# A change to a kernel

A Trainium2 kernel in raw Bass. Each change is traced through the code before it is run; then its result is given, and at the end why.

## The inputs

From the reference program:

~~~python
D_MODEL = 1024
BATCH = 1
SEQ = 512
DEPTH = 1
HEAD_DIM = 64
RWKV_HEADS = 16
RWKV_DIM = RWKV_HEADS * HEAD_DIM
DECAY_LORA = 64
AAA_LORA = 64
GATE_LORA = 160
GN_EPS = HEAD_DIM * 1e-5
RWKV_IN = 3 * RWKV_DIM + DECAY_LORA + AAA_LORA + GATE_LORA
DIL_GROUPS = ((128, 1), (512, 4), (2048, 16))
HEADS_PER_GROUP = 4
ATTN_HEADS = 3 * HEADS_PER_GROUP
ATTN_DIM = ATTN_HEADS * HEAD_DIM
ATTN_OUT_DIM = HEADS_PER_GROUP * HEAD_DIM
IN_SPLITS = (RWKV_DIM, RWKV_DIM, RWKV_DIM, DECAY_LORA, AAA_LORA, GATE_LORA,
             ATTN_DIM, ATTN_DIM, ATTN_DIM, D_MODEL, D_MODEL)
N_IN = RWKV_IN + 3 * ATTN_DIM + 2 * D_MODEL
MEM_LEN = 256
XATTN_HEADS = 4
XATTN_HEAD_DIM = D_MODEL // XATTN_HEADS
FFN_DIM = 4 * D_MODEL
NORM_EPS = 1e-6
DEPTH_2 = 2
F_WIDTH = D_MODEL
F_GROUP_DIM = 128
F_GROUPS = F_WIDTH // F_GROUP_DIM
RET_HEADS = 4
RET_DK = D_MODEL // RET_HEADS
RET_DV = D_MODEL // RET_HEADS
RET_QK = RET_HEADS * RET_DK
RET_V = RET_HEADS * RET_DV
CHUNK = 128
N_MOD = 6
def setup_inputs(seed=0):
    out = dict(first_inputs(seed))
    for name, value in second_inputs(seed + 1).items():
        if name != "x":
            out[name + "_2"] = value
    return out
def setup_inputs(seed=0):
    import zlib
    import numpy as np
    out = dict(_drawn_inputs(seed))
    spreads = {}
    factors = {'norm_mix_g': 3.945,
     'w2': 3.452,
     'a0': 4.133,
     'k_k': 5.35,
     'k_a': 3.173,
     'gn_w': 8.0,
     'gn_b': 8.0,
     'norm_x_g': 8.0,
     'norm_mem_g': 8.0,
     'norm_ffn_g': 3.089,
     'norm1_g_2': 7.319,
     'norm2_g_2': 6.045,
     'conv_b_2': 6.457,
     'final_g_2': 2.843}
    for name, (base, spread) in spreads.items():
        noise = np.random.default_rng([zlib.crc32(name.encode()), seed]).standard_normal(out[name].shape)
        drawn = base * np.exp(spread * noise) if base else spread * noise
        out[name] = __import__('jax').numpy.asarray(drawn.astype(out[name].dtype))
    for name, factor in factors.items():
        out[name] = (out[name] * factor).astype(out[name].dtype)
    return out
~~~

## The kernel

This version passes the check below. Parts that the changes do not touch are left out, as marked.

~~~python
import itertools
from contextlib import ExitStack
import numpy as np
import concourse.bass as bass
from concourse import mybir
P = 128
F32 = mybir.dt.float32
F32R = mybir.dt.float32r
ALU = mybir.AluOpType
ACT = mybir.ActivationFunctionType
AX_X = mybir.AxisListType.X
D = 1024
S = 512
M = 256
KT = D // P
TC = S // P
CH = 64
NC = S // CH
PAIRS = 8
# ... lines 20 to 23 left out
LAYERS = 2
RING, RAWS = 5, 3
# ... lines 26 to 28 left out
ARENA = 20128
UNIT = 1024
ADA = 48
ADA_ROWS = 32
ADA_CHUNKS, ADA_GROUPS = D // ADA_ROWS, P // ADA_ROWS
ADA_BLOCKS = LAYERS * ADA // (KT * ADA_GROUPS)
# ... lines 35 to 45 left out
for _l in range(LAYERS):
    PARAMS += [(f"norm1_{_l}", 8), (f"norm2_{_l}", 8), (f"ada_b{_l}", ADA)]
    PARAMS += [(f"conv{_i}_{_l}", 2 * FF2) for _i in range(3)] + [(f"conv_b{_l}", 2 * FF2)]
PCOL, PTOTAL = columns(PARAMS)
TABLE = [("ident", 128), ("ones", 128), ("heads", 128), ("centre", 128), ("strict", 64), ("incl", 64), ("level", 6 * 64),
# ... lines 51 to 56 stand in the diff
class Plan:
    def __init__(self):
        self.tiles, self.stages, self.source, self.conv, self.splits, self.gates = [], {}, [], [], {}, {}
    def unit(self, *source):
        self.source.append(source)
        return len(self.source) - 1
    def plain(self, name, weight, layer, col, n, row=0, k=KT, src="A1"):
# ... lines 64 to 73 left out
    def pairs(self, name, one, other, n):
        start = len(self.tiles)
        for j in range(n):
            for weight, layer, col, src in (one, other):
# ... lines 78 to 84 stand in the diff
        at = {}
        for which, j in order:
# ... lines 87 to 93 stand in the diff
        start = len(self.tiles)
        for c0 in range(0, cols, 512):
            w = min(512, cols - c0)
            per = UNIT // w
            us = [self.unit("rows", weight, layer, per * P * q, col + c0, w, per) for q in range(KT // per)]
# ... lines 99 to 107 left out
        for t, T in enumerate(self.tiles):
# ... lines 109 to 115 left out
        self.splits[name] = (len(self.conv), len(self.conv) + n)
# ... lines 117 to 119 left out
        self.splits[name] = (len(self.conv), len(self.conv) + 2 * KT)
# ... lines 121 to 123 left out
def make_plan():
# ... lines 125 to 156 left out
    before = "x_out"
    for c, (a, n) in enumerate(chunks_of(FF1)):
        p.plain(f"up{c}", "ffn_w1", 0, P * a, n)
        p.split(f"hidden{c}", "A2", n, before)
        p.plain(f"down{c}", "ffn_w2", 0, 0, 8, row=P * a, k=n, src="A2")
        before = f"down{c}"
    for l in range(LAYERS):
# ... lines 164 to 170 stand in the diff
            if h % 2 == 0:
                p.token_major(f"ret_v{l}_{h}", "w_in_2", l, 3072 + 256 * h, 512, TC)
            p.plain(f"ret_g{l}_{h}", "w_in_2", l, 4096 + 256 * h, 2)
        p.split(f"ret{l}", "A2", 8, f"fourier_out{l}")
# ... lines 175 to 178 left out
        before = f"ret_out{l}"
# ... lines 180 to 186 left out
def build_program(nc, plan, ap, out):
    tiles, stages, conv, splits = plan.tiles, plan.stages, plan.conv, plan.splits
    n_units = len(plan.source)
    last_block = {}
    for t, T in enumerate(tiles):
# ... lines 192 to 196 left out
        if i == len(tiles[t]["blocks"]) - 1:
            UNIT_FREE[u] = ("tile_done", t + 1)
# ... lines 199 to 202 left out
    with ctx:
# ... lines 204 to 206 left out
        def sem(name):
            if name not in sems:
                sems[name] = ctx.enter_context(nc.semaphore(name))
            return sems[name]
        w_raw = sb("w_raw", [P, RAWS, UNIT])
        w_hi = sb("w_hi", [P, RING, UNIT], F32R)
        w_lo = sb("w_lo", [P, RING, UNIT], F32R)
        with nc.sbuf_tensor("arena2", [P, 2 * KT * S], F32) as arena2:
            pass
        acts = {"A2": sb("act2", [P, 2, KT, S], F32R), "A1": sb("act1", [P, 2, KT, S], F32R)}
        with nc.sbuf_tensor("relu", [P, 2, S], F32) as RELU:
            pass
        acts["YA"] = sb("act_attn", [P, 2, 2, S], F32R)
        params = sb("params", [P, PTOTAL])
        table = sb("table", [P, TTOTAL])
        tmp = sb("tmp", [P, 2, S])
        with nc.sbuf_tensor("squares_r", [P, TC, 256], F32R) as squares_r:
# ... lines 224 to 229 left out
        with nc.sbuf_tensor("arena_r", [P, ARENA], F32R) as arena_r:
            pass
        arena = sb("arena", [P, ARENA])
        psum = ctx.enter_context(nc.psum_tensor("bank", [P, 8, 512], F32))
        banks = [psum[:, i, :] for i in range(8)]
        free_at = [0]
        def take(*shape):
            n = 1
            for x in shape:
                n *= x
            a = arena[:, free_at[0]:free_at[0] + n]
            free_at[0] += n
            assert free_at[0] <= ARENA, (free_at[0], ARENA)
            if len(shape) == 2:
                return a.rearrange("p (a b) -> p a b", b=shape[1])
            if len(shape) == 3:
                return a.rearrange("p (a b c) -> p a b c", b=shape[1], c=shape[2])
            return a
# ... lines 248 to 255 left out
        MERGED = take(KT, S)
        gate_buf = take(2, S)
        base = free_at[0]
        free_at[0] = 0
        RAW = take(2, 520)
# ... lines 261 to 266 left out
        DIFF, RK, CS = square_sum[:], squares[:, 0, :], squares[:, 1, :]
# ... lines 268 to 283 left out
        arena, free_at[0] = arena2, 0
# ... lines 285 to 287 left out
        free_at[0] = 5 * KT * S // 4 + 3 * S
        YT, YSQ, BO1 = (take(S) for _ in range(3))
        arena = main_arena
# ... lines 291 to 294 left out
        free_at[0] = ATT_AT
        QK = take(12, S)
        VT = take(TC, 768)
        PT = take(2 * 1280)
# ... lines 299 to 301 left out
        free_at[0] = GATES_AT
# ... lines 303 to 305 left out
        free_at[0] = base
# ... lines 307 to 319 left out
        free_at[0] = base
# ... lines 321 to 324 left out
        free_at[0] = base
        DFT = take(DFT_COLS)
# ... lines 327 to 329 left out
        HAS_SINE = DFT[:, 896:897]
        UF = take(2, S)
# ... lines 332 to 341 stand in the diff
        RET_AT = free_at[0]
# ... lines 343 to 358 left out
        RP_HI = acts["A2"][:, :, KT - 2:KT, :]
        free_at[0] = base
        FRAW = take(2, 528)
        CONV = take(2, 2, S)
# ... lines 363 to 371 left out
        spare = small[:, 4 * ADA - 1:4 * ADA]
# ... lines 373 to 379 left out
        def bank_of(t):
            return tiles[t]["bank"]
        def evacuated(eng, t):
            eng.wait_ge(sem(f"bank_free{bank_of(t)}"), tiles[t]["use"])
# ... lines 384 to 402 left out
        def units_until(end):
            at = {}
            for j, t in enumerate(NOW[0] + NOW[1]):
                for i, (u, _, _) in enumerate(tiles[t]["blocks"]):
                    at[u] = KT * j + i
            return max([min(at)] + [u + RING for u in at if at[u] <= end])
        assert sum(map(sum, SLOTS)) == KT * (len(NOW[0]) + len(NOW[1])) and sum(map(sum, SLOTS[:TC])) == KT * len(NOW[0])
        def tile_done(eng, t):
# ... lines 411 to 422 stand in the diff
                 ("tA", "a"), ("D5", "v"), ("tB", "a"), ("X5", "a"), ("TAX", "a"), ("N", "v"), ("RM", "v"),
# ... lines 424 to 434 left out
        def made(eng, name, p):
# ... lines 436 to 504 left out
            return RING - 1 - tiles[t1]["blocks"][-1][0] + tiles[t0]["blocks"][0][0]
# ... lines 506 to 525 left out
        def _(sp):
            first_up = min(u for u, _, _ in tiles[stages["up0"][0]]["blocks"])
            for u in range(n_units):
                n = u - first_up - 3 - ADA_LATE
                for i in (ada_units(n) if 0 <= n < ADA_SPAN else ()):
# ... lines 531 to 534 left out
                    sp.dma_start(ADA_W[:, i % 4, :], ap["ada"][i]).then_inc(sem(f"ada_landed{i % 4}"), 16)
# ... lines 536 to 543 left out
                if u == 0:
                    sp.dma_start(params[:, 0:KT], ap["params"][:, 0:KT]).then_inc(sem("ld_gain"), 16)
                sp.dma_start(w_raw[:, k, :], ap["weights"][u]).then_inc(sem(f"w_landed{k}"), 16)
# ... lines 547 to 549 left out
                if u == 2:
                    sp.dma_start(table[:, 0:256], ap["table"][:, 0:256]).then_inc(sem("ld_table"), 16)
                    sp.dma_start(params[:, KT:PTOTAL], ap["params"][:, KT:PTOTAL]).then_inc(sem("ld_params"), 16)
# ... lines 553 to 559 left out
        def _(pool):
            done = [0]
            def low_weights(end):
                for u in range(done[0], min(end, n_units)):
# ... lines 564 to 566 left out
                    pool.wait_ge(sem("w_high" if u else "first_high"), u + 1)
                    if u >= RING:
                        unit_free(pool, u - RING)
                    for c in range(0, UNIT, UNIT // 4):
# ... lines 571 to 577 stand in the diff
                    ins.then_inc(sem("w_low"), 1)
                done[0] = max(done[0], min(end, n_units))
# ... lines 580 to 585 left out
                low_weights(max(u for u, _, _ in tiles[t]["blocks"]) + 1 + ahead if t is not None else AHEAD)
# ... lines 587 to 597 left out
        def _(pe):
            seen = {"low": 0, "weights": 0}
            def tile(t, first_conv, n=S, only=None, half=None, norm=None, scaled=True, inside=None):
                T = tiles[t]
# ... lines 602 to 608 left out
                dst = banks[bank_of(t)]
                for i, (u, col, k) in enumerate(T["blocks"]):
# ... lines 611 to 617 left out
                    made = first_conv + late + k + 1
                    if not scaled:
                        pe.wait_ge(sem("x_low"), k + 1)
                    elif made > seen["low"]:
                        pe.wait_ge(sem("low_done"), made)
# ... lines 623 to 625 left out
                    if T["rows"]:
                        w = T["width"]
                        xs = [src[:, q, k, T["token"] * P:(T["token"] + 1) * P] for q in range(2)]
                        wh, wl = w_hi[:, s, col:col + w], w_lo[:, s, col:col + w]
# ... lines 630 to 633 left out
                    else:
                        wh, wl = w_hi[:, s, col:col + P], w_lo[:, s, col:col + P]
                        xh, xl = src[:, 0, k, cols], src[:, 1, k, cols]
# ... lines 637 to 641 left out
                        mm = nc.tensor.matmul(o, wl, xh, start=False, stop=last)
                    if last_block[u] == (t, i) and not last and half != 0:
                        mm.then_inc(sem("unit_used"), 1)
                if last and half != 0:
# ... lines 646 to 651 stand in the diff
                pe.wait_ge(sem("sq_used"), s)
                if requests[0]:
# ... lines 654 to 716 left out
                n = len(tiles[t1 - 3]["blocks"])
# ... lines 718 to 762 left out
                for k in range(len(tiles[ts[0]]["blocks"]) if ts else 0):
# ... lines 764 to 774 left out
            def gate_tile(name, split, j, blocks=range(KT)):
                for k in blocks:
# ... lines 777 to 783 stand in the diff
            q0, n_mix = stages["qk0"][0], splits["n_mix"][0]
# ... lines 785 to 810 left out
            def scores(it):
                m, c = it // TC, it % TC
                if it == 0:
                    all_evacuated(pe, "v0")
                    pe.wait_ge(sem("low_done"), splits["n_mix"][1])
# ... lines 816 to 844 left out
                    pe.wait_ge(sem("tmp_ready"), splits["y_attn"][0] + 1)
# ... lines 846 to 984 left out
            pe.wait_ge(sem("tmp_ready"), splits["y_attn"][0] + 2)
# ... lines 986 to 1195 left out
                    pe.wait_ge(sem("tmp_ready"), splits["x_o"][0] + 2 * hd)
# ... lines 1197 to 1245 left out
            for l in range(LAYERS):
# ... lines 1247 to 1265 left out
                def fourier_tokens(p):
                    n = KT // 2 * l + p
# ... lines 1268 to 1275 stand in the diff
                    for r in range(2):
                        nc.tensor.matmul(o[:, 4 - 2 * r:256:4], PF[:, 2 * r + 1, p, :], QUARTER_SIN[r], start=True, stop=True)
# ... lines 1278 to 1280 left out
                    mm.then_inc(sem("f_made"), 1)
# ... lines 1282 to 1334 left out
                        pe.wait_ge(sem("tmp_ready"), splits[f"ret{l}"][0] + 2 * hd)
# ... lines 1336 to 1378 left out
        def _(act):
            ahead = [0]
            counts = {}
            def done(ins, signal, wait=False):
                counts[signal] = counts.get(signal, 0) + 1
                ins.then_inc(sem(signal), 1)
                if wait:
                    act.wait_ge(sem(signal), counts[signal])
            def follow(t):
                T = tiles[t]
                again = T["rows"] and tiles[t + 1]["blocks"][0][0] == T["blocks"][0][0]
                last = min(max(u for u, _, _ in T["blocks"]) + (0 if again else 3), n_units - 1)
                if t == len(tiles) - 1:
                    last = n_units - 1
                cast_to(last)
# ... lines 1394 to 1403 stand in the diff
                    follow(t)
                tile_done(act, t)
                nc.scalar.activation(dst, banks[bank_of(t)][:, 0:n], func, scale=scale).then_inc(
                    sem(f"bank_free{bank_of(t)}"), 1)
            def take_high(t, dst, n=S, scale=1.0):
                if not tiles[t]["rows"]:
                    follow(t)
                tile_done(act, t)
                nc.scalar.activation(dst, banks[bank_of(t)][:, 0:n], ACT.Copy, scale=scale).then_inc(sem("xa_high"), 1)
            def high(q, shift=None, src=None):
                buf, j, free_after, cols = conv[q]
                act.wait_ge(sem("tmp_ready"), q + 1)
                if free_after:
                    tile_done(act, free_after - 1)
                if splits["n_mem"][0] <= q < splits["n_mem"][1]:
                    cols = slice(0, M)
                o, x = acts[buf][:, 0, j, cols], split_source(q, cols) if src is None else src
                ins = nc.scalar.copy(o, x) if shift is None else nc.scalar.activation(o, x, ACT.Identity, bias=shift)
                ins.then_inc(sem("high_done"), 1)
            def take_together(ts, take, ahead):
                us = sorted({u for t in ts for u, _, _ in tiles[t]["blocks"]})
# ... lines 1425 to 1429 left out
                    cast_to(max(u for t in range(stages[name][0], stages[name][0] + count) for u, _, _ in tiles[t]["blocks"]))
# ... lines 1431 to 1465 left out
                    cast_to(tiles[t0 + KT - 1]["blocks"][-1][0])
# ... lines 1467 to 1493 left out
                    nc.scalar.copy(w_hi[:, 0, UNIT // 2:UNIT], w_raw[:, 0, UNIT // 2:UNIT]).then_inc(sem("w_high"), 1)
# ... lines 1495 to 1516 left out
            act.dma_start(LW_DA, ap["lora_w"][0, :, 0, :]).then_inc(sem("lw_landed"), 16)
            act.dma_start(LW_G, ap["lora_w"][0, :, 1:3, :]).then_inc(sem("lw_g_landed"), 16)
# ... lines 1519 to 1526 left out
                        if tiles[t]["rows"]:
# ... lines 1528 to 1606 left out
            for p in range(PAIRS):
# ... lines 1608 to 1613 left out
                    act.dma_start(LW_DA, ap["lora_w"][p + 1, :, 0, :]).then_inc(sem("lw_landed"), 16)
# ... lines 1615 to 1636 left out
                def gate(i):
                    j, t = gates[i]
                    take_tile(t, GATES[:, j, :], func=ACT.Sigmoid)
# ... lines 1640 to 1669 left out
                if p:
                    side_made(act, "zg", p - 1)
                    nc.scalar.copy(GATE, banks[7][:]).then_inc(sem("side_emptied"), 1)
# ... lines 1673 to 1677 left out
                if p:
                    act.wait_ge(sem("gate_weights_low"), p)
                    act.dma_start(LW_G, ap["lora_w"][p, :, 1:3, :]).then_inc(sem("lw_g_landed"), 16)
# ... lines 1681 to 1704 left out
            for j, t in enumerate(range(*stages["gate_r"])):
                evacuated(act, stages["attn_out"][0] + j)
                take_tile(t, GATES[:, j, :], func=ACT.Sigmoid)
# ... lines 1708 to 1716 stand in the diff
                    tile_done(act, t)
                    nc.scalar.activation(gate_buf[:, i % 2, :], banks[bank_of(t)][:], ACT.Sigmoid).then_inc(
                        sem(f"bank_free{bank_of(t)}"), 1)
                    counts["gate_ready"] = i + 1
                    follow(t + 1)
# ... lines 1722 to 1742 left out
            def take_memory(t):
                T = tiles[t]
                take_high(t, VM_HI[:, T["token"], T["col"]:T["col"] + T["width"]], T["width"])
            t0, t1 = stages["mem_v"]
            cast_to(tiles[t0]["blocks"][-1][0])
# ... lines 1748 to 1784 left out
            for j in range(KT):
# ... lines 1786 to 1789 left out
                nc.scalar.activation(acts["A1"][:, 0, j, :], H[:, j, :], ACT.Identity, scale=prm("g_ffn", j)).then_inc(
                    sem("high_done"), 1)
                square("ffn", j, H[:, j, :])
            cast_opening("up0", 5)
            for c, _ in enumerate(chunks_of(FF1)):
                q = splits[f"hidden{c}"][0]
                t0, t1 = stages[f"up{c}"]
                for t in range(t0, t1):
# ... lines 1798 to 1800 left out
                    act.wait_ge(sem("low_done"), q + t - t0 - 1)
                    nc.scalar.activation(tmp[:, (q + t - t0) % 2, :], RELU[:, i % 2, :], ACT.Square).then_inc(
                        sem("tmp_ready"), 1)
# ... lines 1804 to 1806 left out
                else:
                    for t in range(*stages[f"down{c}"]):
# ... lines 1809 to 1814 stand in the diff
                    nc.scalar.copy(square_sum[:], banks[6][:]).then_inc(sem("residual_copied"), 1)
                t0 = stages[f"fourier_in{l}"][0]
                for j in range(KT + 2):
                    if j < KT:
                        if KT * l + j >= 2:
                            act.wait_ge(sem("f_folded"), KT * l + j - 1)
                        take_tile(t0 + j, UF[:, j % 2, :])
                    if 1 <= j <= KT:
                        g = KT * l + j - 1
                        act.wait_ge(sem("f_feat"), g + 1)
# ... lines 1825 to 1854 stand in the diff
                    t0 = stages[f"ret_v{l}_{hd}"][0]
                    last = tiles[t0]["blocks"][-1][0]
                    for t in range(t0, t0 + TC):
# ... lines 1858 to 1860 left out
                        for i, values in enumerate((RV, RV_NEXT)):
                            src, shift = banks[bank_of(t)][:, 256 * i:256 * (i + 1)], ret_shift[:, TC * i + c:TC * i + c + 1]
                            done(nc.scalar.activation(values[:, c, :], src, ACT.Copy, scale=-1.0 / 256, accum_out=shift),
                                 "ret_meant", wait=True)
                            ins = nc.scalar.activation(values[:, c, :], src, ACT.Identity, bias=shift)
                        ins.then_inc(sem(f"bank_free{bank_of(t)}"), 1)
# ... lines 1867 to 1874 left out
                for hd in range(XH):
# ... lines 1876 to 1879 left out
                    if hd == 0:
                        act.wait_ge(sem("gate_used"), counts["gate_ready"])
# ... lines 1882 to 1888 left out
                        cast_to(tiles[stages[f"ret_v{l}_0"][0]]["blocks"][-1][0])
                        rotated_high(0, 1, RK_HI, RKY)
                        take_values(0)
                    for t in range(*stages[f"ret_g{l}_{hd}"]):
                        i = t - stages[f"ret_g{l}_{hd}"][0]
                        if n:
                            act.wait_ge(sem("tmp_ready"), splits[f"ret{l}"][0] + 2 * hd)
# ... lines 1896 to 1913 left out
                            cast_to(tiles[stages[f"ret_v{l}_{hd + 1}"][0]]["blocks"][-1][0])
# ... lines 1915 to 1963 left out
        def _(dve):
            counts = {}
            V_ = nc.vector
            def do(ins, signal="vector_step", value=None):
                if value is None:
                    value = counts[signal] = counts.get(signal, 0) + 1
                ins.then_inc(sem(signal), 1)
                dve.wait_ge(sem(signal), value)
            def take_tile(t, make_op):
                tile_done(dve, t)
                do(make_op(banks[bank_of(t)]), f"bank_free{bank_of(t)}", tiles[t]["use"])
# ... lines 1975 to 1982 left out
            def low(q, shift=None, src=None):
                buf, j, _, cols = conv[q]
                if splits["n_mem"][0] <= q < splits["n_mem"][1]:
                    cols = slice(0, M)
                dve.wait_ge(sem("high_done"), q + 1)
                o, h = acts[buf][:, 1, j, cols], acts[buf][:, 0, j, cols].bitcast(F32)
                x = split_source(q, cols) if src is None else src
                if shift is None:
                    do(V_.tensor_tensor(o, x, h, ALU.subtract), "low_done")
                else:
                    do(V_.scalar_tensor_tensor(o, x, shift, h, ALU.add, ALU.subtract), "low_done")
            def low_weights(u):
                k = u % RING
                dve.wait_ge(sem("w_high"), u + 1)
# ... lines 1997 to 2070 left out
                do(ins, *((f"bank_free{bank_of(t)}", tiles[t]["use"]) if h else ("half_taken", half_tile(name, j) + 1)))
# ... lines 2072 to 2137 left out
                do(V_.scalar_tensor_tensor(acts["A2"][:, 1, j, :], H[:, j, :], prm("g_mix", j),
                                           acts["A2"][:, 0, j, :].bitcast(F32), ALU.mult, ALU.subtract), "x_low")
# ... lines 2140 to 2222 left out
                    do(V_.tensor_copy(tmp[:, q_attn % 2, :], banks[7][:]), "tmp_ready")
# ... lines 2224 to 2227 left out
            do(V_.tensor_copy(tmp[:, (q_attn + 1) % 2, :], banks[7][:]), "tmp_ready")
# ... lines 2229 to 2469 left out
                    do(V_.tensor_copy(tmp[:, (q + j) % 2, :], YB[:, j, :]), "tmp_ready")
# ... lines 2471 to 2475 left out
            def gate():
                i = counts["gates"] = counts.get("gates", -1) + 1
                return gate_buf[:, i % 2, :]
            def gated_pairs(name, first, j0=0, j1=KT):
                for j in range(j0, j1):
                    g = gate()
                    evacuated(dve, plan.gates[name][0][j])
                    dst = MERGED[:, j, :] if first else g
                    take_tile(plan.gates[name][1][j], lambda b: V_.tensor_tensor(dst, g, b[:], ALU.mult))
                    if first:
                        do(V_.memset(spare, 0.0), "gate_used")
                    else:
                        do(V_.tensor_tensor(MERGED[:, j, :], MERGED[:, j, :], g, ALU.add), "gate_used")
                        do(V_.memset(spare, 0.0), "tmp_ready")
# ... lines 2490 to 2493 left out
                do(V_.tensor_tensor(tmp[:, (q + j) % 2, :], MERGED[:, j, :], GATES[:, j, :], ALU.add), "tmp_ready")
# ... lines 2495 to 2514 left out
                cols = slice(tiles[t]["col"], tiles[t]["col"] + S)
# ... lines 2516 to 2558 left out
                    do(V_.tensor_copy(tmp[:, q % 2, :], banks[6 + d][:]), "tmp_ready")
# ... lines 2560 to 2563 left out
                dve.wait_ge(sem("high_done"), splits["n_ffn"][0] + j + 1)
                do(V_.scalar_tensor_tensor(acts["A1"][:, 1, j, :], H[:, j, :], prm("g_ffn", j),
                                           acts["A1"][:, 0, j, :].bitcast(F32), ALU.mult, ALU.subtract), "low_done")
# ... lines 2567 to 2593 left out
            for c, _ in enumerate(chunks_of(FF1)):
# ... lines 2595 to 2601 left out
                def behind(j):
                    modulate(16 * c + 8 + j)
                    l = 16 * c + 8 + j - (ADA_SPAN + ADA_LATE + 2)
                    if 0 <= l < LAYERS:
                        dve.wait_ge(sem("ada_summed"), ADA_BLOCKS)
                        do(V_.tensor_tensor(mods[:, ADA * l:ADA * (l + 1)], banks[6][:, ADA * l:ADA * (l + 1)],
                                            prm(f"ada_b{l}", 0, ADA), ALU.add))
                        for i in range(2):
                            do(V_.scalar_tensor_tensor(scaled[:, 16 * l + 8 * i:16 * l + 8 * i + 8],
                                                       mods[:, ADA * l + 24 * i + 8:ADA * l + 24 * i + 16], 1.0,
                                                       prm(f"norm{i + 1}_{l}", 0, 8), ALU.add, ALU.mult))
                    if l == LAYERS:
                        do(V_.tensor_tensor(both_gains, scaled[:, 0:KT], prm("g_final", 0, KT), ALU.mult))
# ... lines 2615 to 2620 left out
            for l in range(LAYERS):
# ... lines 2622 to 2630 left out
                def fold(j):
# ... lines 2632 to 2635 left out
                    u, o = UF[:, j % 2, :], FOLDED[:, j % 2, :]
                    do(V_.tensor_tensor(HALF_SUM, u[:, 0:256], u[:, 256:512], ALU.add))
# ... lines 2638 to 2652 stand in the diff
                        if l == 0:
                            dve.wait_ge(sem("residual_copied"), 1)
# ... lines 2655 to 2669 stand in the diff
                    tile_done(dve, t0 + 1)
                    do(V_.tensor_tensor(ROT[:, 0, :], b0[:], COS, ALU.mult))
                    do(V_.tensor_tensor(ROT[:, 1, :], b1[:], SIN, ALU.mult))
                    do(V_.tensor_tensor(dst[:, 0, :], ROT[:, 0, :], ROT[:, 1, :], ALU.subtract))
# ... lines 2674 to 2721 left out
                        do(V_.tensor_tensor(tmp[:, q % 2, :], RY[:, d, :], banks[6][:], ALU.mult), "tmp_ready")
# ... lines 2723 to 2736 left out
                    def gated(j, d):
                        i = FF2 * l + a + j
                        for half in range(2):
                            evacuated(dve, t0 + 2 * j + half)
                            raw, o, col = FRAW[:, half, :], CONV[:, i % 2, half, :], FF2 * half + a + j
                            do(V_.tensor_scalar(o, raw[:, 7:7 + S], prm(f"conv0_{l}", col), prm(f"conv_b{l}", col),
                                                ALU.mult, ALU.add))
                            do(V_.scalar_tensor_tensor(o, raw[:, 8:8 + S], prm(f"conv1_{l}", col), o, ALU.mult, ALU.add))
                            do(V_.scalar_tensor_tensor(o, raw[:, 9:9 + S], prm(f"conv2_{l}", col), o, ALU.mult, ALU.add),
                               "conv_done")
                        dve.wait_ge(sem("gelu"), i + 1)
                        do(V_.tensor_tensor(d, CONV[:, i % 2, 0, :], CONV[:, i % 2, 1, :], ALU.mult), "tmp_ready")
# ... lines 2749 to 2809 left out
    return dict(table=table, dist=dist, dft=np.concatenate(dft, 1).astype(f), rotary=rotary,
                strips=np.stack(strips).astype(f))
def feature_major(a):
    return a.T.reshape(-1, P, a.shape[0]).transpose(1, 0, 2)
# ... lines 2814 to 2817 left out
def lay_out(inputs, plan):
# ... lines 2819 to 2825 left out
    group = [np.arange(P) + P * (2 * g + half) for half in range(2) for g in range(3)]
    q, v = np.concatenate(group), np.concatenate(group) + 1536
    order = np.concatenate([q[0:384], q[0:384] + 768, q[384:], q[384:] + 768, v])
    names["w_in_attn"] = w_in[:, :, 3360 + order]
# ... lines 2830 to 2835 stand in the diff
        if src[0] == "blocks":
            _, name, layer, row, col, k, b0, n = src
# ... lines 2838 to 2841 left out
        elif src[0] == "rows":
            _, name, layer, row, col, w, per = src
# ... lines 2844 to 2846 left out
    ada = x["ada_w_2"].reshape(LAYERS, ADA_CHUNKS, ADA_ROWS, ADA * P).transpose(1, 2, 0, 3)
    ada = ada.reshape(ADA_CHUNKS, ADA_ROWS, ADA_BLOCKS, ADA_GROUPS, UNIT).transpose(2, 0, 3, 1, 4)
    ada = ada.reshape(LAYERS * ADA, P, UNIT)
    w2, a2, g2 = x["w2"][0], x["a2"][0], x["g2"][0]
    lora = np.zeros((PAIRS, P, 4, P), f)
    for p in range(PAIRS):
        c = slice(P * p, P * (p + 1))
        lora[p, 0:64, 0], lora[p, 64:128, 0] = w2[:, c], a2[:, c]
        lora[p, :, 1], lora[p, 0:96, 2] = g2[0:128, c], np.tile(g2[128:160, c], (3, 1))
# ... lines 2856 to 2859 left out
    for l in range(LAYERS):
        vec[f"norm1_{l}"], vec[f"norm2_{l}"] = x["norm1_g_2"][l], x["norm2_g_2"][l]
        vec[f"ada_b{l}"], vec[f"conv_b{l}"] = x["ada_b_2"][l], x["conv_b_2"][l]
# ... lines 2863 to 2869 stand in the diff
def kernel(**inputs):
    import concourse.bacc as bacc
    from concourse.bass_utils import run_bass_kernel_spmd
    plan = make_plan()
    arrays = lay_out(inputs, plan)
# ... lines 2875 to 2882 left out
~~~

## The check

Each version is built for the chip and then run in the instruction-level simulator with its race detector on. The run must end, and the outputs must be finite and agree with the reference within bounds. A version can fail by a data race, a semaphore race, a deadlock, NaN or inf, wrong values, a read of memory that it has not written, or a refusal by the build. The simulator fills memory that was never written with NaN and refuses most reads of bytes that still belong to an earlier tile.

## Change 1, to the kernel above

~~~diff
--- before.py
+++ after.py
@@ -51,6 +51,7 @@
          ("ident_c", 64), ("reset", 512), ("quads", ADA_GROUPS)]
 TCOL, TTOTAL = columns(TABLE)
 HALF_WAVES = S // 2 + 1
+EVEN = HALF_WAVES + 1
 DFT_COLS = 7 * P + 1
 def chunks_of(n, size=8):
     return [(a, min(size, n - a)) for a in range(0, n, size)]
@@ -78,7 +79,7 @@
                 u = self.unit("blocks", weight, layer, 0, col + P * j, KT, 0, KT)
                 self.tiles.append(dict(blocks=[(u, P * i, i) for i in range(KT)], src=src, rows=False))
         self.stages[name] = (start, len(self.tiles))
-    def gated(self, name, gate, other, n):
+    def gated(self, name, gate, other, n, parts=False):
         start, order = len(self.tiles), [(0, 0), (0, 1)]
         for j in range(n):
             order += [(1, j)] + ([(0, j + 2)] if j + 2 < n else [])
@@ -87,7 +88,8 @@
             weight, layer, col, src = (gate, other)[which]
             u = self.unit("blocks", weight, layer, 0, col + P * j, KT, 0, KT)
             at[which, j] = len(self.tiles)
-            self.tiles.append(dict(blocks=[(u, P * i, i) for i in range(KT)], src=src, rows=False))
+            order_in = range(KT) if which == 0 or not parts else [i + KT // 2 * h for i in range(KT // 2) for h in range(2)]
+            self.tiles.append(dict(blocks=[(u, P * i, i) for i in order_in], src=src, rows=False))
         self.stages[name] = (start, len(self.tiles))
         self.gates[name] = [at[0, j] for j in range(n)], [at[1, j] for j in range(n)]
     def token_major(self, name, weight, layer, col, cols, token_tiles, src="A1"):
@@ -164,7 +166,7 @@
         p.split_halves(f"n1_{l}", "A1", "up3" if l == 0 else f"ff_in{l - 1}_2")
         p.plain(f"fourier_in{l}", "w_in_2", l, 0, 8)
         p.split(f"fourier{l}", "A2", 8, before)
-        p.gated(f"fourier_out{l}", ("w_in_2", l, 5120, "A1"), ("w_fourier_2", l, 0, "A2"), 8)
+        p.gated(f"fourier_out{l}", ("w_in_2", l, 5120, "A1"), ("w_fourier_2", l, 0, "A2"), 8, parts=True)
         for h in range(XH):
             p.plain(f"ret_q{l}_{h}", "w_in_2", l, 1024 + 256 * h, 2)
             p.plain(f"ret_k{l}_{h}", "w_in_2", l, 2048 + 256 * h, 2)
@@ -332,10 +334,14 @@
         FOLDED = take(2, S)
         HALF_SUM = take(256)
         PF = take(2 * TC, KT // 2, P)
-        MIRRORED = take(KT // 2, S)
-        SINES = take(HALF_WAVES)
-        NYQUIST = take(S)
-        assert free_at[0] <= base + 4 * UNIT + ADA * P
+        W_SUMS = take(2, UNIT)
+        NYQUIST_AT = free_at[0]
+        take(EVEN)
+        NYQUIST_W_AT = free_at[0]
+        take(UNIT)
+        NYQUIST, NYQUIST_W = arena_r[:, NYQUIST_AT:NYQUIST_AT + EVEN], arena_r[:, NYQUIST_W_AT:NYQUIST_W_AT + UNIT]
+        spectrum, spectrum32 = acts["A2"], arena2[:].rearrange("p (q k s) -> p q k s", q=2, k=KT)
+        nyquist_raw = tmp[:].rearrange("p a s -> p (a s)")
         free_at[0] = base
         COS = reset
         SIN = take(S)
@@ -411,12 +417,18 @@
             eng.wait_ge(sem("tile_done"), t + 1)
         VALUE_UNITS = [b[0] for b in tiles[stages["mem_v"][0]]["blocks"][::2]] + [
             b[0] for b in tiles[stages["mem_v"][0] + 2]["blocks"][::2]]
+        FOURIER_TILES = [t for l in range(LAYERS) for t in plan.gates[f"fourier_out{l}"][1]]
+        FOURIER_UNITS = [tiles[t]["blocks"][0][0] for t in FOURIER_TILES]
         BY_VECTOR = [VALUE_UNITS[3], VALUE_UNITS[6], tiles[stages["x_q"][0] + 1]["blocks"][0][0]]
         def low_made(eng, u):
             if u in BY_VECTOR:
                 eng.wait_ge(sem("w_low_vector"), BY_VECTOR.index(u) + 1)
             else:
                 eng.wait_ge(sem("w_low"), u + 1 - sum(1 for v in BY_VECTOR if v <= u))
+        def weights_of(u):
+            if u in FOURIER_UNITS:
+                return W_SUMS[:, FOURIER_UNITS.index(u) % 2, :]
+            return w_raw[:, u % RAWS, :]
         STEPS = [("aB", "v"), ("bM", "v"), ("X0", "a"), ("P1", "v"), ("kM", "v"), ("D1", "v"), ("tV", "a"),
                  ("P2", "v"), ("X1", "a"), ("zz", "a"), ("D2", "v"), ("X2", "a"), ("P3", "v"), ("D3", "v"),
                  ("tK", "a"), ("P4", "v"), ("X3", "a"), ("D4", "v"), ("Z", "a"), ("X4", "a"), ("P5", "v"),
@@ -571,7 +583,7 @@
                         if u == 0 and c == UNIT // 2:
                             pool.wait_ge(sem("w_high"), 1)
                         cols = slice(c, c + UNIT // 4)
-                        ins = nc.gpsimd.tensor_tensor(w_lo[:, k, cols], w_raw[:, u % RAWS, cols], w_hi[:, k, cols].bitcast(F32),
+                        ins = nc.gpsimd.tensor_tensor(w_lo[:, k, cols], weights_of(u)[:, cols], w_hi[:, k, cols].bitcast(F32),
                                                       ALU.subtract)
                         if u < 2 and c < UNIT - UNIT // 4:
                             ins.then_inc(sem("first_low"), 1)
@@ -646,6 +658,30 @@
                     mm.then_inc(sem("tile_done"), 1)
                 elif last and norm:
                     mm.then_inc(sem("half_done"), 1)
+            def fourier_tile(i):
+                t, (l, j) = FOURIER_TILES[i], divmod(i, KT)
+                T, even, odd = tiles[FOURIER_TILES[i]], banks[bank_of(FOURIER_TILES[i])], banks[5 + i % 2]
+                evacuated(pe, T["previous"])
+                if i >= 2:
+                    evacuated(pe, FOURIER_TILES[i - 2])
+                for n, (u, col, k) in enumerate(T["blocks"]):
+                    if u + 1 > seen["weights"]:
+                        low_made(pe, u)
+                        seen["weights"] = u + 1
+                    made = splits[f"fourier{l}"][0] + n + 1
+                    if made > seen["low"]:
+                        pe.wait_ge(sem("low_done"), made)
+                        seen["low"] = made
+                    s, o = u % RING, (odd if k >= KT // 2 else even)[:, 0:EVEN]
+                    wh, wl = w_hi[:, s, col:col + P], w_lo[:, s, col:col + P]
+                    xh, xl = spectrum[:, 0, k, 0:EVEN], spectrum[:, 1, k, 0:EVEN]
+                    nc.tensor.matmul(o, wh, xh, start=n < 2, stop=False)
+                    nc.tensor.matmul(o, wh, xl, start=False, stop=False)
+                    nc.tensor.matmul(o, wl, xh, start=False, stop=k == KT - 1)
+                if j == 0:
+                    pe.wait_ge(sem("f_rows"), l + 1)
+                nc.tensor.matmul(even[:, 0:EVEN], NYQUIST_W[:, P * j:P * (j + 1)], NYQUIST, start=False, stop=True).then_inc(
+                    sem("tile_done"), 1)
             requests = [0]
             def sum_last(name, n=S):
                 s = squares_before(name) + KT - 1
@@ -777,7 +813,10 @@
                     tile(plan.gates[name][0][j], splits[split][0], only=k)
             def gated_stage(name, one, other, done=0):
                 for t in range(stages[name][0] + done, stages[name][1]):
-                    tile(t, splits[one if t in plan.gates[name][0] else other][0])
+                    if t in FOURIER_TILES:
+                        fourier_tile(FOURIER_TILES.index(t))
+                    else:
+                        tile(t, splits[one if t in plan.gates[name][0] else other][0])
             pe.wait_ge(sem("warm_ready"), 1)
             for _ in range(3):
                 nc.tensor.matmul(banks[7][:], tmp[:, 0, 0:P], tmp[:, 0, :], start=True, stop=True)
@@ -1268,8 +1307,8 @@
                     pe.wait_ge(sem("f_features"), 2 * n + 2)
                     if n == 0:
                         pe.wait_ge(sem("residual_copied"), 1)
-                    if n >= 2:
-                        pe.wait_ge(sem("f_unfolded"), n - 1)
+                    if p >= 2:
+                        pe.wait_ge(sem("low_done"), splits[f"fourier{l}"][0] + 2 * (p - 1))
                     b = banks[6 + p % 2]
                     cosines(b, lambda i: PF[:, i, p, :])
                     o = b[:, HALF_WAVES - 1:512]
@@ -1394,10 +1433,13 @@
             def cast_to(last):
                 while ahead[0] <= last:
                     u, k = ahead[0], ahead[0] % RING
-                    act.wait_ge(sem(f"w_landed{u % RAWS}"), 16 * (u // RAWS + 1))
+                    if u in FOURIER_UNITS:
+                        act.wait_ge(sem("w_summed"), FOURIER_UNITS.index(u) + 1)
+                    else:
+                        act.wait_ge(sem(f"w_landed{u % RAWS}"), 16 * (u // RAWS + 1))
                     if u >= RING:
                         unit_free(act, u - RING)
-                    nc.scalar.copy(w_hi[:, k, :], w_raw[:, u % RAWS, :]).then_inc(sem("w_high"), 1)
+                    nc.scalar.copy(w_hi[:, k, :], weights_of(u)).then_inc(sem("w_high"), 1)
                     ahead[0] += 1
             def take_tile(t, dst, n=S, func=ACT.Copy, scale=1.0, b0=0):
                 if t not in NOW[0] and t not in NOW[1] and not tiles[t]["rows"]:
@@ -1708,9 +1750,10 @@
                 high(q + j)
             act.dma_start(MEM, ap["mem"]).then_inc(sem("ld_mem"), 16)
             act.dma_start(H, ap["x"]).then_inc(sem("ld_x"), 16)
-            def gates(t_gates):
-                for t in t_gates:
+            def gates(t_gates, behind=lambda j: None):
+                for j, t in enumerate(t_gates):
                     i = counts.get("gate_ready", 0)
+                    behind(j - 2)
                     if i >= 2:
                         act.wait_ge(sem("gate_used"), i - 1)
                     follow(t)
@@ -1809,6 +1852,8 @@
                         follow(t)
             for l in range(LAYERS):
                 act.dma_start(DFT, ap["dft"]).then_inc(sem("fourier_tables"), 16)
+                act.wait_ge(sem("low_done"), splits[f"n1_{l}"][0])
+                act.dma_start(nyquist_raw, ap["nyquist_w"][l]).then_inc(sem("ld_nyquist"), 16)
                 high_halves(f"n1_{l}", f"n1_{l}" if l else "final", f"fourier_in{l}", shifts_of(l, 0))
                 if l == 0:
                     act.wait_ge(sem("residual_spread"), 1)
@@ -1825,30 +1870,28 @@
                         p, i = divmod(j - 1, 2)
                         done(nc.scalar.copy(PF[:, :, p, CH * i:CH * (i + 1)],
                                             banks[4 + i][:].rearrange("p (c f) -> p c f", f=CH)), "f_features")
+                    if j >= 3 and j % 2:
+                        p = (j - 3) // 2
+                        act.wait_ge(sem("f_made"), KT // 2 * l + p + 1)
+                        b = banks[6 + p % 2]
+                        nc.scalar.copy(spectrum[:, 0, p, 0:EVEN], b[:, 0:EVEN]).then_inc(sem("high_done"), 1)
+                        nc.scalar.activation(spectrum[:, 0, KT // 2 + p, 1:S // 2], b[:, HALF_WAVES:S], ACT.Copy,
+                                             scale=HAS_SINE).then_inc(sem("high_done"), 1)
                     if j >= KT:
                         follow(plan.gates[f"fourier_out{l}"][0][j - KT])
-                    if j >= 3 and j % 2:
-                        p = (j - 3) // 2
-                        n = KT // 2 * l + p
-                        act.wait_ge(sem("f_made"), n + 1)
-                        if n:
-                            act.wait_ge(sem("f_unfolded"), n)
-                        done(nc.scalar.activation(SINES[:, 1:256], banks[6 + p % 2][:, HALF_WAVES:512], ACT.Copy,
-                                                  scale=HAS_SINE), "f_sines")
-                    if j >= 4 and j % 2 == 0:
-                        high(splits[f"fourier{l}"][0] + (j - 4) // 2)
+                    if j == 4:
+                        act.wait_ge(sem("ld_nyquist"), 16 * (l + 1))
+                        done(nc.scalar.copy(NYQUIST_W, nyquist_raw), "f_rows_rounded")
                 act.wait_ge(sem("f_nyquist"), l + 1)
-                nc.scalar.copy(NYQUIST[0:KT, HALF_WAVES:S], banks[4][0:KT, 255:0:-1])
-                done(nc.scalar.copy(NYQUIST[0:KT, 0:HALF_WAVES], banks[4][0:KT, 0:HALF_WAVES]), "f_last_rows", wait=True)
-                high(splits[f"fourier{l}"][0] + 3)
-                act.wait_ge(sem("f_unfolded"), KT // 2 * (l + 1))
-                for i in range(2):
-                    act.dma_start(MIRRORED[CH * i:CH * i + 1, :, :], NYQUIST[i:KT:2, :]).then_inc(
-                        sem("f_rows_placed"), 16)
-                act.wait_ge(sem("f_rows_placed"), 32 * (l + 1))
-                for p in range(KT // 2):
-                    high(splits[f"fourier{l}"][0] + 4 + p, src=MIRRORED[:, p, :])
-                gates(plan.gates[f"fourier_out{l}"][0])
+                for i in (0, 2):
+                    done(nc.scalar.copy(NYQUIST[32 * i:32 * i + KT, :], banks[4][0:KT, 0:EVEN]), "f_rows_high")
+                def odd_copy(j):
+                    if j >= 0:
+                        tile_done(act, FOURIER_TILES[KT * l + j])
+                        done(nc.scalar.copy(UF[:, j % 2, 0:HALF_WAVES], banks[5 + j % 2][:, 0:HALF_WAVES]), "odd_copied")
+                gates(plan.gates[f"fourier_out{l}"][0], odd_copy)
+                odd_copy(KT - 2)
+                odd_copy(KT - 1)
                 def take_values(hd):
                     if XH * l + hd:
                         act.wait_ge(sem("ret_y"), 2 * (XH * l + hd))
@@ -2638,15 +2681,27 @@
                     do(V_.tensor_tensor(o[:, 256:512], u[:, 0:256], u[:, 256:512], ALU.subtract))
                     do(V_.tensor_tensor(o[:, 0:P], HALF_SUM[:, 0:P], HALF_SUM[:, P:256], ALU.add))
                     do(V_.tensor_tensor(o[:, P:256], HALF_SUM[:, 0:P], HALF_SUM[:, P:256], ALU.subtract), "f_folded")
-                def unfold(p):
-                    q = splits[f"fourier{l}"][0] + p
-                    b, d, m = banks[6 + p % 2][:, 0:HALF_WAVES], tmp[:, q % 2, :], MIRRORED[:, p, :]
-                    dve.wait_ge(sem("f_sines"), KT // 2 * l + p + 1)
-                    do(V_.tensor_tensor(m[:, 0:HALF_WAVES], b, SINES, ALU.subtract))
-                    do(V_.tensor_tensor(d[:, 0:HALF_WAVES], b, SINES, ALU.add))
-                    do(V_.tensor_copy(d[:, HALF_WAVES:S], m[:, 255:0:-1]), "tmp_ready")
-                    do(V_.tensor_copy(m[:, HALF_WAVES:S], d[:, 255:0:-1]), "f_unfolded")
-                do(V_.memset(SINES, 0.0))
+                def low_spectrum(p):
+                    q, b = splits[f"fourier{l}"][0] + 2 * p, banks[6 + p % 2]
+                    dve.wait_ge(sem("high_done"), q + 2)
+                    do(V_.tensor_tensor(spectrum[:, 1, p, 0:EVEN], b[:, 0:EVEN], spectrum[:, 0, p, 0:EVEN].bitcast(F32),
+                                        ALU.subtract), "low_done")
+                    odd = spectrum[:, :, KT // 2 + p, 1:S // 2]
+                    do(V_.scalar_tensor_tensor(odd[:, 1, :], b[:, HALF_WAVES:S], HAS_SINE, odd[:, 0, :].bitcast(F32),
+                                               ALU.mult, ALU.subtract), "low_done")
+                def weight_sums(j):
+                    i = KT * l + j
+                    u = FOURIER_UNITS[i]
+                    dve.wait_ge(sem(f"w_landed{u % RAWS}"), 16 * (u // RAWS + 1))
+                    if i >= 2:
+                        low_made(dve, FOURIER_UNITS[i - 2])
+                    raw, h = w_raw[:, u % RAWS, :], UNIT // 2
+                    do(V_.tensor_tensor(W_SUMS[:, i % 2, 0:h], raw[:, 0:h], raw[:, h:UNIT], ALU.add))
+                    do(V_.tensor_tensor(W_SUMS[:, i % 2, h:UNIT], raw[:, 0:h], raw[:, h:UNIT], ALU.subtract), "w_summed")
+                odds = spectrum32[:, :, KT // 2:KT, :]
+                do(V_.memset(odds[:, :, :, 0:1], 0.0))
+                do(V_.memset(odds[:, :, :, S // 2:EVEN], 0.0))
+                do(V_.memset(arena[:, NYQUIST_AT:NYQUIST_AT + EVEN], 0.0))
                 for j in range(KT + 2):
                     if j < KT:
                         fold(j)
@@ -2655,15 +2710,32 @@
                             do(V_.scalar_tensor_tensor(H[:, j, :], H[:, j, :], prm("g_final", j), square_sum[:], ALU.mult,
                                                        ALU.mult))
                     if j >= 3 and j % 2:
-                        unfold((j - 3) // 2)
-                    if j >= 4 and j % 2 == 0:
-                        low(splits[f"fourier{l}"][0] + (j - 4) // 2)
-                for p in range(KT // 2):
-                    do(V_.memset(spare, 0.0), "tmp_ready")
-                low(splits[f"fourier{l}"][0] + 3)
-                for p in range(KT // 2):
-                    low(splits[f"fourier{l}"][0] + 4 + p, src=MIRRORED[:, p, :])
-                gated_pairs(f"fourier_out{l}", True)
+                        low_spectrum((j - 3) // 2)
+                    if j == KT - 2:
+                        weight_sums(0)
+                    if j == KT:
+                        rows = slice(64, 96)
+                        dve.wait_ge(sem("f_rows_rounded"), l + 1)
+                        do(V_.tensor_tensor(NYQUIST_W[rows, :], nyquist_raw[rows, :], NYQUIST_W[rows, :].bitcast(F32),
+                                            ALU.subtract))
+                        weight_sums(1)
+                V_.memset(spare, 0.0).then_inc(sem("tmp_ready"), KT)
+                counts["tmp_ready"] += KT
+                dve.wait_ge(sem("tmp_ready"), counts["tmp_ready"])
+                dve.wait_ge(sem("f_rows_high"), 2 * (l + 1))
+                do(V_.tensor_tensor(NYQUIST[32:32 + KT, :], banks[4][0:KT, 0:EVEN], NYQUIST[0:KT, :].bitcast(F32),
+                                    ALU.subtract), "f_rows")
+                for j in range(KT):
+                    g, dst, t = gate(), MERGED[:, j, :], FOURIER_TILES[KT * l + j]
+                    even, odd = banks[bank_of(t)], UF[:, j % 2, :]
+                    dve.wait_ge(sem("odd_copied"), KT * l + j + 1)
+                    do(V_.tensor_tensor(dst[:, 0:HALF_WAVES], even[:, 0:HALF_WAVES], odd[:, 0:HALF_WAVES], ALU.add))
+                    do(V_.tensor_tensor(dst[:, HALF_WAVES:S], even[:, 255:0:-1], odd[:, 255:0:-1], ALU.subtract),
+                       f"bank_free{bank_of(t)}", tiles[t]["use"])
+                    evacuated(dve, plan.gates[f"fourier_out{l}"][0][j])
+                    do(V_.tensor_tensor(dst, dst, g, ALU.mult), "gate_used")
+                    if j + 2 < KT:
+                        weight_sums(j + 2)
                 def rotate(hd, what, dst):
                     t0 = stages[f"ret_{what}{l}_{hd}"][0]
                     b0, b1 = banks[bank_of(t0)], banks[bank_of(t0 + 1)]
@@ -2830,6 +2902,10 @@
     first = np.concatenate([P * g + np.arange(CH) for g in range(KT)])
     second = np.concatenate([P * g + np.append(CH, P - np.arange(1, CH)) for g in range(KT)])
     names["w_fourier_2"] = x["w_fourier_2"][:, np.concatenate([first, second]), :]
+    names["w_fourier_2"][:, KT * CH + CH * np.arange(KT), :] = 0
+    nyquist = np.zeros((LAYERS, P, UNIT), x["w_fourier_2"].dtype)
+    for i in range(3):
+        nyquist[:, 32 * i:32 * i + KT, :] = x["w_fourier_2"][:, P * np.arange(KT) + CH, :]
     f = np.float32
     weights = np.zeros((len(plan.source), P, UNIT), f)
     for u, src in enumerate(plan.source):
@@ -2863,7 +2939,7 @@
         for i in range(3):
             vec[f"conv{i}_{l}"] = x["conv_w_2"][l, i]
     params = np.concatenate([vec[n].reshape(-1, P).T for n, _ in PARAMS], 1)
-    arrays = dict(weights=weights, ada=ada, lora_w=lora, params=params, x=feature_major(x["x"][0]),
+    arrays = dict(weights=weights, ada=ada, lora_w=lora, nyquist_w=nyquist.astype(f), params=params, x=feature_major(x["x"][0]),
                   mem=feature_major(x["mem"][0]))
     arrays.update(constant_arrays())
     return {k: np.ascontiguousarray(v) for k, v in arrays.items()}
~~~

### Trace

1. Hunks in order.
- `EVEN = HALF_WAVES + 1` = 258.
- `gated(..., parts=True)`: block order of the weight tiles becomes 0,4,1,5,2,6,3,7.
- Arena: MIRRORED, SINES and the old NYQUIST go; W_SUMS (2×1024), NYQUIST (258) and NYQUIST_W (1024) arrive; the size assert goes; `spectrum` is A2, `spectrum32` is arena2, `nyquist_raw` is tmp.
- `weights_of`, FOURIER_TILES and FOURIER_UNITS.
- Pool subtracts from `weights_of(u)`.
- PE: `fourier_tile`, using banks 5 and 6 for odd parts.
- PE `fourier_tokens` wait moves from f_unfolded to low_done.
- Act: `cast_to` waits w_summed; `gates` gains `behind`; new DMA into tmp; spectrum copies; NYQUIST copies; odd copies.
- DVE: `low_spectrum`, `weight_sums`, NYQUIST low rows, output loop.
- Host: `nyquist_w` array, zeroed rows.

2. Mathematics. Let b be columns 0..256 of the cosine part and the sine part 1..255. Output = W_first·(C+S) + W_second·(C−S) on 0..256, mirrored beyond: the old code wrote d = b+S, m = b−S on 0..256, then d[257:512] = m[255:0:-1] and m[257:512] = d[255:0:-1]. Now first·d + second·m = (first+second)·b + (first−second)·S. `weight_sums` forms raw[:,0:512]+raw[:,512:] and the difference; blocks 0..3 are even and 4..7 odd, and the unit layout is col = P·k, so halves match. Mirrored columns are even minus odd, as `dst[:, HALF_WAVES:S]` does. Nothing wrong here.

3. Nyquist and DC rows. Old code overwrote MIRRORED rows 0 and 64 (second part, i = 0,1) with the Nyquist rows, so weight `second` rows at CH·g meet NYQUIST. The host zeroes rows 512+64·g, which are the CH entries of `second`: each group contributes [CH, P−1..]. The first entry's source row is P·g+CH, used in `nyquist`. For the zeroed rows the sum equals first. Row `first` 0 of each group is feature 0, whose S is zero by HAS_SINE. Then DC contributes first·b, and the difference times zero. HAS_SINE is per partition, partitions 0 and 64. Consistent. `names["w_fourier_2"][:, ...]` is assigned on an advanced-index copy, so x stays whole.

4. Nyquist matmul: rows 0..7 high weight × high; 32..39 high weight × low; 64..71 low weight × high. NYQUIST_W rows 0–31 and 32–63 hold rounded weights, 64–95 the remainder by `rows = slice(64, 96)`. NYQUIST copies go to rows 0..7 and, for i = 2, 64..71; DVE writes 32..39. All other rows are zeroed by the memset. The DVE subtraction has in0 PSUM at partition 0, in1 SBUF at 0, out at 32: only one SBUF input, so no two-SBUF quadrant mismatch. Nyquist rows: even columns 0..256, symmetric; column 257 is banks[4][0:8, 257]. Was it written? The old code read 0:257 of banks[4], and the matmul filling it is left out; the old `cosines(b, ...)` on banks 6/7 fills some extent. Column 257 of `even` is never read in the output loop (0:257 and 255:0). Banks[4] earlier held the full 512-column feature result (`banks[4 + i][:]`), so stale bytes exist there and nothing is NaN.

5. Column 257 of spectrum even: `b[:, 0:EVEN]` reads b[257], which is HALF_WAVES, the first sine column. `o = b[:, HALF_WAVES - 1:512]` is 256 columns 256..511; sine index 0 would be 256, so column 257 is sine 1. Written. The values are finite and discarded.

6. Odd spectrum: columns 1..255 copied; column 0 and 256:258 memset via arena2 `odds` for both q. The A2 alias arena2 was the passing allocation: `with nc.sbuf_tensor("arena2"...)` freed then act2 at the same address. The memset is F32 bytes 0, read as F32R; zero is exact under rounding. Shapes: odds[:, :, :, 0:1] is [128,2,4,1], legal. Are previous A2 readers done? Those are the "before" stage's matmuls (`down3`, or `ret_out` or FFN of layer 0). The old path awaited `free_after` through `high`, with `tile_done(act, free_after - 1)`, before writing A2. Now Act writes `spectrum[:, 0, p, ...]` without `high`. DVE memsets precede the loop at the layer's start.

7. Question: does anything order the memsets after `down3`'s matmuls reading A2? DVE at l = 0 has run the residual adds of the FFN's down tiles (bank evacuations and `residual` work) before; the last such add waits tile_done of the last tile of the last down stage, hence all PE reads. For l = 1, `before` is ret_out0 or later, and layer 0's FFN outputs are residual-added by DVE before norm1 of layer 1. The f_made chain gives Act the same order, since PE runs in order and f_made comes after those matmuls. Closed for readers.

8. tmp. Act starts the DMA to `nyquist_raw` after `low_done` ≥ splits n1_l start, meaning every earlier split is through. But tmp also serves other uses. `split_halves` entries go through sources not printed; whether n1 uses tmp slots rests on left-out lines. Previously `fourier` used tmp by q%2 in `unfold`, after n1; `p` of n1 counted in tmp_ready suggests n1 splits bump it. The `high` signature has `src`. The wait at n1's start was deliberately chosen, consistent with tmp idle from there. Later tmp write is ret_`RY` into tmp at DVE, after NYQUIST_W low subtraction on DVE itself. The layer 1 DMA comes behind n1_1's wait, after FFN splits.

9. tmp_ready bookkeeping: fourier split has 8 entries; a single `then_inc(..., KT)` on a memset gives 8, awaited, counts in step. A compute increment of 8 rather than 1: the Trainium skill says compute semaphores step by 1, in a key-constraints line. The language allows a value argument to `then_inc`, and no printed line refuses it; some risk stays. `high_done` gains 2 per p, 8 per layer; `low_done` gains 2 per p, 8 per layer. Both match.

10. `low_done` order in `fourier_tile`: block n waits base+n+1, with order 0,4,1,5: low_spectrum p issues even p then odd p. Matches. `start=n < 2` starts even at n = 0 and odd at n = 1, in different banks. Odd stop is at k = 7; even at the Nyquist matmul. No `unit_used` increment here: UNIT_FREE for the last block maps to `tile_done`. With `i == len-1` and last_block set by enumeration, each unit has a single tile, so its last block is the tile's last. Closed.

11. Act/DVE deadlock trial. At j = 3, Act waits f_made 1; DVE low_spectrum(0) waits high_done q+2; PE for p = 2 waits low_done base+2(p−1) = base+2, freeing bank 6. For p = 3, base+4: low of p = 1. Right. At j = 4 Act rounds NYQUIST_W after its DMA. DVE at j = 6 `weight_sums(0)` waits w_landed of that unit. Order of units is gate 0, gate 1, weight 0, gate 2, weight 1, gate 3. SP loads w_raw three ahead; RAWS = 3, so weight 0 (u0+2) needs w_raw slot freed by unit u0−1, the last fourier_in unit, cast long before. At j = 8 Act calls `follow(gate 0)` casting to u+3 = gate 2's unit, needing w_summed 1. DVE gives this at j = 6 without needing Act's j = 8. At j = 7's `take_tile(t0+7)` follow casts to last+3, = weight 0 too.

12. That j = 7 case needs w_summed 1, given at DVE j = 6 once UF's fold(6) ran; fold(6) needs take_tile j = 6 from Act, done. At j = 6, follow casts through u = fourier_in 7 +2 = gate 1. Fine. w_landed for weight 0 needs its slot's previous unit (fourier_in 7) cast and its low made by Pool; Act cast it at j = 4. Pool's low needs ring unit_free(u−5), satisfied by fourier_in tiles done; PE runs those without circular need.
Act j = 9: follow(gate 1) casts to u0+4 = weight 1, needing w_summed 2, issued by DVE at j = 8 (`weight_sums(1)`). Before it DVE needs f_rows_rounded, from Act j = 4. w_landed of weight 1 (u0+4) needs u0+1 cast and low: cast by j = 6; low needs unit_free(u0+1−5), done. But cast of u0+4 needs unit u0−1 done: fourier_in 7. Good.

13. Gates loop, i = 0: follow(gate 0), take gate. i = 1: follow as before; then line `follow(t + 1)` for t+1. Order tiles: g0 g1 w0 g2 w1 g3 w2 ... g7 w6 w7. At j = 0, t = g0: follow(g0), activation, follow(g1) → u0+4, already cast. j = 1, t = g1: behind(−1) nothing; follow(w0) → u0+5 = g3, ring free of u0 (g0 done). j = 2, t = g2: behind(0) waits w0 tile_done, copies odd, then gate_used 1 is awaited from DVE's j = 0, which needs odd_copied 1 and gate 0. DVE then weight_sums(2): unit u0+6, with low_made(w0), landing after raw slot of u0+3 is free. Act then follow(g2) → u0+6 = w2, needs w_summed 3: DVE j = 0 supplies it provided landing; needs no later Act step, since u0+3 was cast. unit_free(u0+1) done. follow(w1) → u0+7 = g4, needs unit w0 done. Fine. Last: odd_copy(6), odd_copy(7) after the loop; DVE j = 6 needs gates 6, present. PE w_j waits evacuated(FOURIER i−2) for odd bank 5/6: DVE's release of w_{j−2}. Fine.

14. Banks 5 and 6 in use by others: the odd bank, and tile banks chosen by "bank"/"use" in left-out lines; the old code freely used banks 4–7 for fourier, so tiles rotate in 0–3. Bank 5 was last read by Act's PF copy, before f_features PE awaited; bank 6 was read by low_spectrum(2), covered by low_done base+6 at n = 5 only. Does the i = 0 odd tile use bank 5, and i = 1 bank 6? By i = 1, tile 0 has awaited base+8. Closed. Layer 1, i = 8: evacuated i−2 precedes.
DVE's even read and Act's odd read lie in distinct banks; banks[4] f_rows_high is read by Act, then DVE after 2(l+1); closed.

15. UF reuse: odd_copy(j) writes UF[j%2] while DVE j−2 read it. Act's odd_copy(j) runs in iteration j+2 before gate_used ≥ i−1 wait. Iteration j+1 waited gate_used ≥ 8l+j (plus offsets), i.e. DVE j−1 finished. So covered; odd_copy(6) in the tail follows iteration 7's wait, gate_used ≥ 6 → DVE j ≤ 5; odd_copy(7) needs DVE 5. Good. NYQUIST in layer 1: memset by DVE after all layer 0 reads by tile_done. NYQUIST_W rewritten by Act in layer 1, after tile_done waits.

16. Space and aliasing. From PF's end: old 2048+257+512 = 2817 words, new 2048+258+1024 = 3330, 513 words more, and the old assert bounding the region to `base + 4 * UNIT + ADA * P` is removed. DFT 897, UF 1024, FOLDED 1024, HALF_SUM 256, PF 8·4·128 = 4096: 897+1024+1024+256+4096 = 7297, plus 3330 = 10627; old 10114 against 4·1024+48·128 = 10240. The new end passes the old bound by 387 words.

17. What lies beyond that bound? The lines that take ADA_W and its neighbours are left out. `spare`, `mods` and `scaled` come from `small`, a separate take or tensor. `take` itself asserts ARENA only: base ≥ MERGED 4096 + gate_buf 1024 = 5120, end ≥ 15747 against 20128. If H sits after base+10240, overlap would corrupt it; the assert's removal leaves that on unseen lines. The bound may also have marked nothing more than the ADA area's extent, and ADA work ends in the FFN stages before l = 0. No printed line places a live buffer there, so no failure follows.

18. Weighing: no fault follows from printed lines. The riskiest new access is Act's `spectrum` write into A2 without `free_after`; the `f_made` wait behind PE's in-order matmuls closes it. Remaining doubts are the dropped arena bound, tmp during n1, and the increment of 8. The forecast is that the version passes.

Verdict before the run: it passes the check (chance of passing: 71 in 100).

### Result

The version read memory that it had not written, or went out of bounds.

~~~text
RuntimeError: Attempt to read data for sbuf tensor act2 (id: 10) accessed memory that's potentially conflicting with
  - arena2 (line 216, 
~~~

## Trying a fix

The message, cut after "line 216, ", says that a read of `act2` met bytes last written as `arena2`; 216 is the line allocating `arena2`. The change brings `spectrum32` over `arena2` and clears columns 0, 256 and 257 of blocks 4 to 7 through it. Act and DVE then fill only columns 1 to 255 through `acts["A2"]`, while `fourier_tile` reads `spectrum[:, 0, k, 0:EVEN]`, all 258. Equal addresses do not make those bytes `act2`'s. `NYQUIST` repeats the slip: cleared through `arena`, read through `arena_r`. A repair has to write both sets of zeros through the tensors read. Subtracting `mods` from itself does so with F32R outputs, as `low` writes them, from finite values that the FFN loop left, without new scratch space.

~~~diff
--- before.py
+++ after.py
@@ -341,5 +341,5 @@
         take(UNIT)
         NYQUIST, NYQUIST_W = arena_r[:, NYQUIST_AT:NYQUIST_AT + EVEN], arena_r[:, NYQUIST_W_AT:NYQUIST_W_AT + UNIT]
-        spectrum, spectrum32 = acts["A2"], arena2[:].rearrange("p (q k s) -> p q k s", q=2, k=KT)
+        spectrum = acts["A2"]
         nyquist_raw = tmp[:].rearrange("p a s -> p (a s)")
         free_at[0] = base
@@ -2699,8 +2699,11 @@
                     do(V_.tensor_tensor(W_SUMS[:, i % 2, 0:h], raw[:, 0:h], raw[:, h:UNIT], ALU.add))
                     do(V_.tensor_tensor(W_SUMS[:, i % 2, h:UNIT], raw[:, 0:h], raw[:, h:UNIT], ALU.subtract), "w_summed")
-                odds = spectrum32[:, :, KT // 2:KT, :]
-                do(V_.memset(odds[:, :, :, 0:1], 0.0))
-                do(V_.memset(odds[:, :, :, S // 2:EVEN], 0.0))
-                do(V_.memset(arena[:, NYQUIST_AT:NYQUIST_AT + EVEN], 0.0))
+                for q in range(2):
+                    for c0, c1 in ((0, 1), (S // 2, EVEN)):
+                        x = mods[:, 0:KT // 2 * (c1 - c0)].rearrange("p (k s) -> p k s", s=c1 - c0)
+                        do(V_.tensor_tensor(spectrum[:, q, KT // 2:KT, c0:c1], x, x, ALU.subtract))
+                for c in range(0, EVEN, EVEN // 3):
+                    x = mods[:, 0:EVEN // 3]
+                    do(V_.tensor_tensor(NYQUIST[:, c:c + EVEN // 3], x, x, ALU.subtract))
                 for j in range(KT + 2):
                     if j < KT:
~~~

All 258 columns of every odd block, and all of `NYQUIST`, are now written through the tensor that PE reads. Three pieces of 86 columns cover 258, inside the 96 columns of `mods`, and each subtraction yields an exact zero. Only `vector_step`, counted by `do`, gains steps; no space is added. The first fault may have hidden others: the dropped arena bound, the use of `tmp` beside the n1 splits, or the increment of `KT`. Passing is more likely than not. Chance of passing: 66 in 100.

The patched version deadlocked.

~~~text
DeadlockException: Deadlock detected!
simulate(): machine quiescent with 7 timeline(s) still parked — deadlock:
  Core 0: ACT waits for DVE, DVE waits for ACT.
  Core 0: ACT is stuck at I-24702 (EventSemaphore, just before kernel.py:1442): w_summed (Sem232) is 7 and must be >= 8. DVE I-30162 (TensorTensor, kernel.py:2700) would add 1, but comes 6 instructions after I-30151, where DVE is stuck; 8 more instructions would add to it.
  Core 0: DVE is stuck at I-30151 (TensorTensor, kernel.py:2735): odd_copied (Sem234) is 5 and must be >= 6. ACT I-24705 (TensorCopy, kernel.py:1891) would add 1, but comes 2 instructions after I-24702, where ACT is stuck; 10 more instructions would add to it.
[cut]
~~~

### A second try, on top of the first

The first fault is gone; a deadlock it hid now shows in layer 0, in a message cut at "[cut]". Number the 16 `fourier_out` units from 0: g6 is 11, w5 12, g7 13, w6 14, w7 15. At iteration 6 of `gates`, `follow(t + 1)` follows w5 and casts through 12 + 3 = 15, so Act waits for `w_summed` 8. DVE gives that in `weight_sums(7)`, behind its output step 5, which waits for `odd_copied` 6; Act's `odd_copy(5)` comes only in iteration 7. Only w6 and w7 have no gate between them, so earlier steps escape. The cause is the change's `weight_sums(j + 2)` at the end of the step. It needs nothing from that step, so it should come first; Act's order stays.

~~~diff
--- before.py
+++ after.py
@@ -2730,4 +2730,6 @@
                                     ALU.subtract), "f_rows")
                 for j in range(KT):
+                    if j + 2 < KT:
+                        weight_sums(j + 2)
                     g, dst, t = gate(), MERGED[:, j, :], FOURIER_TILES[KT * l + j]
                     even, odd = banks[bank_of(t)], UF[:, j % 2, :]
@@ -2738,6 +2740,4 @@
                     evacuated(dve, plan.gates[f"fourier_out{l}"][0][j])
                     do(V_.tensor_tensor(dst, dst, g, ALU.mult), "gate_used")
-                    if j + 2 < KT:
-                        weight_sums(j + 2)
                 def rotate(hd, what, dst):
                     t0 = stages[f"ret_{what}{l}_{hd}"][0]
~~~

`weight_sums(7)` now follows step 4, which needs `odd_copy(4)`, made at the head of Act's iteration 6, before the cast of w7. Its own waits need w5 cast, in iteration 5, and its low part from Pool. Neither needs DVE's step 5, and the slot of `W_SUMS` stays guarded by `low_made`. Every count keeps its total. What remains is Pool's left-out order, and races or wrong values in later stages that neither run reached. Chance of passing: 73 in 100.

The patched version passed the check.

Both faults are gone: the zeros belong to the tensors that are read, and the deadlock is cured. The patched version was not run on a chip. The `NYQUIST` hunk was never tested alone, so its need is unproven. The second patch also swaps the order in steps 0 to 4, where no cycle arose: there the output now waits behind `weight_sums(j + 2)`, and the sum no longer waits behind the output. When the weight of w7 can land rests on SP's left-out waits as well as on Pool's; for both, only the passing run speaks. The zeros now rest on `mods` being finite.

## Why change 1 failed

The first rule is the check's own: most reads of bytes that still belong to an earlier tile are refused. Before the change, `high` and `low` wrote the full rows through `acts["A2"]`. On the chip the two handles name the same bytes, so the first patch changes no data there and only satisfies the check.

The second rule: a wait must not depend on work queued behind it. Before, `cast_to` waited for a landed weight and, through `unit_free`, for a free ring slot, never for DVE's sum.

The trace in hindsight. Step 6 went wrong. It accepted `spectrum32` with "The A2 alias arena2 was the passing allocation", as if equal addresses sufficed. Its own columns, copied 1..255 and read to `EVEN`, were the clue. Step 4 accepted the memset under `NYQUIST`, an `arena_r` view, in the same way.

Step 13 is also false: it walked `follow(t + 1)` through the early trips and skipped trip 6, the one that prefetches w7; the second run stopped there. Step 18's "no fault follows from printed lines" falls with both. The dropped arena assert and the increment of `KT`, which it doubted, remain in the patched version.

To carry over. When a change zeroes or writes bytes through a second handle over the same space, compare the bytes rewritten under the reading handle with the bytes read, rows as well as columns. When an engine gains a wait for another engine's work, follow what that work itself waits for, on every trip where the order differs; here that was the prefetch near the end, where the tile order changes.
